# HGRN2 intra-chunk scores: levels below 32 computed in 32-by-32 diagonal blocks, with compact masks and one score tile shared by both head halves

A Trainium2 kernel in Tile, reviewed for correctness before it was run.

## The reference

~~~python
import jax, jax.numpy as jnp
from jax import lax
import numpy as np
D_MODEL = 2048
BATCH = 1
SEQ = 256
DEPTH = 1
CHUNK = 64
N_MEM = 256
HG_WIDTH = D_MODEL // 2
HG_KDIM = 128
HG_HEADS = HG_WIDTH // HG_KDIM
HG_VDIM = HG_WIDTH // HG_HEADS
LRU_WIDTH = D_MODEL // 2
LRU_BLOCKS = 8
LRU_BLOCK = LRU_WIDTH // LRU_BLOCKS
CONV_WIDTH = 4
LRU_C = 8.0
XA_HEADS = 4
XA_HEAD_DIM = D_MODEL // XA_HEADS
D_FF = 256 * ((8 * D_MODEL // 3 + 255) // 256)
N_BRANCH = 2
IN_COLS = 4 * HG_WIDTH + 2 * LRU_WIDTH + N_BRANCH * D_MODEL
EPS = 1e-6
kernel_name = 'hybrid_hgrn2_rglru_gated_merge_macaron'
def rms_norm(x, g):
    xf = x.astype(jnp.float32)
    y = xf * lax.rsqrt(jnp.mean(xf * xf, axis=-1, keepdims=True) + EPS)
    return (y * g.astype(jnp.float32)).astype(x.dtype)
def swiglu(h, w_up, w_down):
    gate, up = jnp.split(h @ w_up, 2, axis=-1)
    return (jax.nn.silu(gate) * up) @ w_down
def hgrn2_chunked(q, f_logit, v, lb):
    B, S, H, K = q.shape
    V = v.shape[-1]
    nc = S // CHUNK
    qf = jax.nn.silu(q.astype(jnp.float32))
    f = lb + (1.0 - lb) * jax.nn.sigmoid(f_logit.astype(jnp.float32))
    log_f = jnp.log(f)
    k = 1.0 - f
    vf = v.astype(jnp.float32)
    def to_chunks(t):
        return t.reshape(B, nc, CHUNK, H, t.shape[-1]).transpose(1, 0, 3, 2, 4)
    tri = jnp.tril(jnp.ones((CHUNK, CHUNK), dtype=bool))
    def step(state, inp):
        qc, kc, vc, gc = inp
        b = jnp.cumsum(gc, axis=2)
        o_inter = jnp.einsum('bhtk,bhkv->bhtv', qc * jnp.exp(b), state)
        rel = b[:, :, :, None, :] - b[:, :, None, :, :]
        decay = jnp.where(tri[None, None, :, :, None], jnp.exp(jnp.minimum(rel, 0.0)), 0.0)
        scores = jnp.einsum('bhtk,bhsk,bhtsk->bhts', qc, kc, decay)
        o_intra = jnp.einsum('bhts,bhsv->bhtv', scores, vc)
        b_last = b[:, :, -1, :]
        k_dec = kc * jnp.exp(b_last[:, :, None, :] - b)
        state = jnp.exp(b_last)[..., None] * state + jnp.einsum('bhsk,bhsv->bhkv', k_dec, vc)
        return state, o_inter + o_intra
    state0 = jnp.zeros((B, H, K, V), jnp.float32)
    _, o = lax.scan(step, state0, (to_chunks(qf), to_chunks(k), to_chunks(vf), to_chunks(log_f)))
    return o.transpose(1, 0, 3, 2, 4).reshape(B, S, H, V)
def rglru_branch(xb, gate, conv_w, conv_b, wa, ba, wx, bx, lam):
    B, S, W = xb.shape
    xp = jnp.pad(xb, ((0, 0), (CONV_WIDTH - 1, 0), (0, 0)))
    xc = conv_b
    for j in range(CONV_WIDTH):
        xc = xc + xp[:, CONV_WIDTH - 1 - j:CONV_WIDTH - 1 - j + S, :] * conv_w[j]
    blocks = xc.reshape(B, S, LRU_BLOCKS, LRU_BLOCK)
    r = jax.nn.sigmoid((jnp.einsum('bsnh,nhk->bsnk', blocks, wa).reshape(B, S, W) + ba).astype(jnp.float32))
    i = jax.nn.sigmoid((jnp.einsum('bsnh,nhk->bsnk', blocks, wx).reshape(B, S, W) + bx).astype(jnp.float32))
    log_a = LRU_C * r * jax.nn.log_sigmoid(lam.astype(jnp.float32))
    a = jnp.exp(log_a)
    mult = jnp.sqrt(-jnp.expm1(2.0 * log_a))
    mult = jnp.where((jnp.arange(S) == 0)[None, :, None], 1.0, mult)
    u = xc.astype(jnp.float32) * i * mult
    def combine(c1, c2):
        a1, b1 = c1
        a2, b2 = c2
        return (a1 * a2, a2 * b1 + b2)
    _, h = lax.associative_scan(combine, (a, u), axis=1)
    return (h * jax.nn.gelu(gate.astype(jnp.float32))).astype(xb.dtype)
def cross_attention(h, m, wq, wkv, wo):
    B, S, D = h.shape
    M = m.shape[1]
    q = (h @ wq).reshape(B, S, XA_HEADS, XA_HEAD_DIM)
    k, v = jnp.split(m @ wkv, 2, axis=-1)
    k = k.reshape(B, M, XA_HEADS, XA_HEAD_DIM)
    v = v.reshape(B, M, XA_HEADS, XA_HEAD_DIM)
    s = jnp.einsum('bshd,bmhd->bhsm', q, k).astype(jnp.float32) * (XA_HEAD_DIM ** -0.5)
    p = jax.nn.softmax(s, axis=-1).astype(v.dtype)
    o = jnp.einsum('bhsm,bmhd->bshd', p, v).reshape(B, S, D)
    return o @ wo
def setup_inputs(seed: int = 0) -> dict:
    key = jax.random.key(seed)
    ks = jax.random.split(key, 32)
    f32 = jnp.float32
    def nrm(k, shape, fan_in):
        return jax.random.normal(k, shape, f32) * (fan_in ** -0.5)
    def gain(k, shape):
        return 1.0 + 0.05 * jax.random.normal(k, shape, f32)
    def bias(k, shape):
        return 0.01 * jax.random.normal(k, shape, f32)
    u = jax.random.uniform(ks[16], (DEPTH, LRU_WIDTH), f32, minval=0.9, maxval=0.999)
    p = u ** (1.0 / LRU_C)
    lam = jnp.log(p) - jnp.log1p(-p)
    return {
        'x': jax.random.normal(ks[0], (BATCH, SEQ, D_MODEL), f32),
        'mem': jax.random.normal(ks[1], (BATCH, N_MEM, D_MODEL), f32),
        'ffn1_norm': gain(ks[2], (DEPTH, D_MODEL)),
        'ffn1_w_up': nrm(ks[3], (DEPTH, D_MODEL, 2 * D_FF), D_MODEL),
        'ffn1_w_down': nrm(ks[4], (DEPTH, D_FF, D_MODEL), D_FF),
        'mix_norm': gain(ks[5], (DEPTH, D_MODEL)),
        'w_in': nrm(ks[6], (DEPTH, D_MODEL, IN_COLS), D_MODEL),
        'b_gate': bias(ks[7], (DEPTH, N_BRANCH, D_MODEL)),
        'hgrn_lb_logits': 0.5 * jax.random.normal(ks[8], (DEPTH + 1, HG_WIDTH), f32),
        'hgrn_norm': gain(ks[9], (DEPTH, HG_WIDTH)),
        'conv_w': 0.5 * jax.random.normal(ks[10], (DEPTH, CONV_WIDTH, LRU_WIDTH), f32),
        'conv_b': bias(ks[11], (DEPTH, LRU_WIDTH)),
        'lru_wa': nrm(ks[12], (DEPTH, LRU_BLOCKS, LRU_BLOCK, LRU_BLOCK), LRU_BLOCK),
        'lru_ba': bias(ks[13], (DEPTH, LRU_WIDTH)),
        'lru_wx': nrm(ks[14], (DEPTH, LRU_BLOCKS, LRU_BLOCK, LRU_BLOCK), LRU_BLOCK),
        'lru_bx': bias(ks[15], (DEPTH, LRU_WIDTH)),
        'lru_lambda': lam,
        'w_branch_a': nrm(ks[17], (DEPTH, HG_WIDTH, D_MODEL), HG_WIDTH),
        'w_branch_b': nrm(ks[18], (DEPTH, LRU_WIDTH, D_MODEL), LRU_WIDTH),
        'w_out': nrm(ks[19], (DEPTH, D_MODEL, D_MODEL), D_MODEL),
        'xattn_norm': gain(ks[20], (DEPTH, D_MODEL)),
        'mem_norm': gain(ks[21], (DEPTH, D_MODEL)),
        'xattn_wq': nrm(ks[22], (DEPTH, D_MODEL, D_MODEL), D_MODEL),
        'xattn_wkv': nrm(ks[23], (DEPTH, D_MODEL, 2 * D_MODEL), D_MODEL),
        'xattn_wo': nrm(ks[24], (DEPTH, D_MODEL, D_MODEL), D_MODEL),
        'ffn2_norm': gain(ks[25], (DEPTH, D_MODEL)),
        'ffn2_w_up': nrm(ks[26], (DEPTH, D_MODEL, 2 * D_FF), D_MODEL),
        'ffn2_w_down': nrm(ks[27], (DEPTH, D_FF, D_MODEL), D_FF),
        'final_norm': gain(ks[28], (D_MODEL,)),
    }
def reference(x, mem, ffn1_norm, ffn1_w_up, ffn1_w_down, mix_norm, w_in, b_gate,
              hgrn_lb_logits, hgrn_norm, conv_w, conv_b, lru_wa, lru_ba, lru_wx, lru_bx,
              lru_lambda, w_branch_a, w_branch_b, w_out, xattn_norm, mem_norm, xattn_wq,
              xattn_wkv, xattn_wo, ffn2_norm, ffn2_w_up, ffn2_w_down, final_norm):
    B, S, D = x.shape
    lb_table = jnp.cumsum(jax.nn.softmax(hgrn_lb_logits.astype(jnp.float32), axis=0), axis=0)
    splits = [HG_WIDTH, 2 * HG_WIDTH, 3 * HG_WIDTH, 4 * HG_WIDTH,
              4 * HG_WIDTH + LRU_WIDTH, 4 * HG_WIDTH + 2 * LRU_WIDTH]
    for l in range(DEPTH):
        x = x + 0.5 * swiglu(rms_norm(x, ffn1_norm[l]), ffn1_w_up[l], ffn1_w_down[l])
        h = rms_norm(x, mix_norm[l])
        proj = h @ w_in[l]
        q_a, f_a, i_a, g_a, x_b, gate_b, gates = jnp.split(proj, splits, axis=-1)
        lb = lb_table[l].reshape(HG_HEADS, HG_KDIM)
        o_a = hgrn2_chunked(q_a.reshape(B, S, HG_HEADS, HG_KDIM),
                            f_a.reshape(B, S, HG_HEADS, HG_KDIM),
                            i_a.reshape(B, S, HG_HEADS, HG_VDIM), lb)
        o_a = rms_norm(o_a, hgrn_norm[l].reshape(HG_HEADS, HG_VDIM))
        y_a = (o_a.reshape(B, S, HG_WIDTH) * jax.nn.silu(g_a.astype(jnp.float32))).astype(x.dtype)
        y_b = rglru_branch(x_b, gate_b, conv_w[l], conv_b[l], lru_wa[l], lru_ba[l],
                           lru_wx[l], lru_bx[l], lru_lambda[l])
        g = jax.nn.sigmoid(gates.reshape(B, S, N_BRANCH, D) + b_gate[l])
        merged = g[:, :, 0, :] * (y_a @ w_branch_a[l]) + g[:, :, 1, :] * (y_b @ w_branch_b[l])
        x = x + merged @ w_out[l]
        x = x + cross_attention(rms_norm(x, xattn_norm[l]), rms_norm(mem, mem_norm[l]),
                                xattn_wq[l], xattn_wkv[l], xattn_wo[l])
        x = x + 0.5 * swiglu(rms_norm(x, ffn2_norm[l]), ffn2_w_up[l], ffn2_w_down[l])
    return rms_norm(x, final_norm)
_drawn_inputs = setup_inputs
def setup_inputs(seed=0):
    import zlib
    import numpy as np
    out = dict(_drawn_inputs(seed))
    spreads = {}
    factors = {'b_gate': 8.0,
     'hgrn_lb_logits': 3.172,
     'hgrn_norm': 3.807,
     'conv_b': 4.334,
     'lru_ba': 22.843,
     'lru_bx': 8.0,
     'xattn_norm': 8.0,
     'mem_norm': 8.0,
     'ffn2_norm': 2.937}
    for name, (base, spread) in spreads.items():
        noise = np.random.default_rng([zlib.crc32(name.encode()), seed]).standard_normal(out[name].shape)
        drawn = base * np.exp(spread * noise) if base else spread * noise
        out[name] = __import__('jax').numpy.asarray(drawn.astype(out[name].dtype))
    for name, factor in factors.items():
        out[name] = (out[name] * factor).astype(out[name].dtype)
    return out
~~~

## The kernel before

This version passed the check below.

Parts that the change does not touch are left out, as marked.

~~~python
from contextlib import ExitStack, contextmanager
from itertools import count
import concourse.bass as bass
import concourse.tile as tile
from concourse import mybir
from concourse._compat import with_exitstack
F32 = mybir.dt.float32
F32R = mybir.dt.float32r
ACT = mybir.ActivationFunctionType
ALU = mybir.AluOpType
P = 128
T = 256
D = 2048
KT = D // P
DFF = 5632
FT = DFF // P
NG = DFF // 512
EPS = 1e-6
HEADS = 4
HD = D // HEADS
LEVELS = [1, 2, 4, 8, 16, 32, 64]
BACC = {"dynamic_dma_scratch_size": 1024}
VEC = {}
_at = 0
for _name, _n in [
    ("ffn1_norm", 16), ("mix_norm", 16), ("xattn_norm", 16), ("mem_norm", 16),
    ("ffn2_norm", 16), ("hgrn_norm", 8), ("lb0", 8), ("lb1", 8), ("lam", 8), ("conv_w", 32),
    ("conv_b", 8), ("ba", 8), ("bx", 8),
    ("ident", P), ("masks", 64 * 5),
]:
    VEC[_name] = (_at, _n)
    _at += _n
NVEC = _at
PAD = 16
def ffn_order():
    out, down = [("plain", 0, p) for p in range(8)], [("down", 0, 1, c, 0) for c in range(4)]
    for g in range(1, NG):
        if g < 3:
            out += [(("mixed", "fast")[p % 2], g, p) for p in (0, 1, 2, 3, 5, 4, 7, 6)]
        else:
            out += [("mixed" if p in (0, 6) else "fast", g, p) for p in (1, 3, 0, 4, 2, 6, 5, 7)]
        if g > 2 and g % 2:
            down = [("down", g - 2, 2, c, b) for c in range(4) for b in (g - 2, g - 1)]
        n = 2 if g < 3 else 4
        out, down = out + down[:n], down[n:]
    return out + [("down", NG - 2, 2, c, b) for c in range(4) for b in (NG - 2, NG - 1)]
@with_exitstack
def block_kernel(ctx: ExitStack, tc: tile.TileContext, xT, xin, memT, vec, gfin, bgate, lruw, wu1, wd1, win, wv,
                 wg, wab, wout, wq, wk, wvm, wo, wu2, wd2, out_):
    nc = tc.nc
    pe, dve, act, sp = nc.tensor, nc.vector, nc.scalar, nc.sync
    def pool(name, bufs, **kw):
        return ctx.enter_context(tc.tile_pool(name=name, bufs=bufs, **kw))
    const = pool("const", 1)
    rawp = pool("raw", 3)
    hp = pool("h", 3)
    lp = pool("l", 3)
    slots = pool("slots", 24)
    small = pool("small", 2)
    psum = pool("psum", 8, space=bass.MemoryType.PSUM)
    scoped = {}
    @contextmanager
    def scope(**pools):
        with ExitStack() as inner:
            for name, bufs in pools.items():
                scoped[name] = inner.enter_context(tc.tile_pool(name=name, bufs=bufs, reuse_waits="tile"))
            yield
            scoped.clear()
    def slot(dt=F32, name="slot"):
        return slots.tile([P, 1024], dt, name=name, tag="slot")
    def t1(name="t1"):
        return scoped["tmp"].tile([P, T], F32, name=name, tag="t1")
    def bank(name="acc"):
        return psum.tile([P, 512], F32, name=name, tag="acc")
    vt = const.tile([P, NVEC], F32, name="vt")
    small_n = VEC["ident"][0]
    act.dma_start(vt[:, :small_n], vec[:, :small_n])
    def col(name, i=0, n=1):
        a = VEC[name][0] + i
        return vt[:, a:a + n]
    ones = const.tile([P, P], F32, name="ones")
    dve.memset(ones, 1.0)
    warm = bank("warm")
    for _ in range(16):
        pe.matmul(warm[:, :P], ones, ones, start=True, stop=True)
    eps = const.tile([P, 1], F32, name="eps")
    act.activation(eps, ones[:, :1], ACT.Copy, scale=EPS)
    xt = [const.tile([P, 4 * T], F32, name=f"x{q}") for q in range(4)]
    x = [xt[k // 4][:, (k % 4) * T:(k % 4 + 1) * T] for k in range(KT)]
    ident = col("ident", 0, P)
    done = {}
    def split(h, l, raw):
        done["high"] = act.activation(h, raw, ACT.Copy).ins
        dve.tensor_tensor(out=l, in0=raw, in1=h.bitcast(F32), op=ALU.subtract)
    def split_tiles():
        return hp.tile([P, 2048], F32R, name="h", tag="h"), lp.tile([P, 2048], F32R, name="l", tag="l")
    plan, ahead = [], []
    orders = dict.fromkeys(("ffn1", "ffn2"), ffn_order())
    def plan_ffn(name, wu, wd):
        for e in orders[name]:
            src = wd[e[4], e[3]] if e[0] == "down" else wu[e[1], e[2]]
            kind = "fast" if e[0] == "fast" else "added" if e[0] == "mixed" and e[1] > 2 else "plain"
            plan.append(((name,) + e, src, kind))
    def plan_columns(name, w, which):
# ... lines 105 to 128 left out
    def weights(*key):
        while plan and len(ahead) < 2:
# ... lines 131 to 136 left out
            if plan and plan[0][2] == "added":
                begun.append(begin_added(plan[0][1]))
            ahead.append((k, prepare(src, kind, 4 if i < 4 else 1)))
            if i in rest:
                rest[i]()
# ... lines 142 to 147 left out
    def begin_added(src):
        raw = rawp.tile([P, 2048], F32, name="raw", tag="raw")
        l = lp.tile([P, 2048], F32R, name="l", tag="l")
        sp.dma_start(raw, src)
        act.activation(l, raw, ACT.Copy, scale=-1.0)
        nc.gpsimd.dma_start(l, raw, accum_op=ALU.add)
        return raw, l
    def prepare(src, kind, cuts=1):
        if kind == "added":
            raw, l = begun.pop(0)
            h = hp.tile([P, 2048], F32R, name="h", tag="h")
            done["high"] = act.activation(h, raw, ACT.Copy).ins
            return h, l
        raw = rawp.tile([P, 2048], F32, name="raw", tag="raw")
# ... lines 162 to 169 left out
        td = scoped["td"].tile([P, 2048], F32, name="td", tag="td")
        two = [v[:, a:a + 1024].rearrange("p (i n) -> p i n", i=2) for v, a in ((td, 0), (raw, 512))]
        dve.tensor_tensor(out=two[0], in0=raw[:, None, :512].broadcast_to([P, 2, 512]), in1=two[1], op=ALU.subtract)
        dve.tensor_tensor(out=td[:, 1024:1536], in0=raw[:, 1024:1536], in1=td[:, :512], op=ALU.subtract)
        dve.tensor_tensor(out=td[:, 1536:], in0=raw[:, 1536:], in1=td[:, 1024:1536], op=ALU.subtract)
        h, l = split_tiles()
        split(h[:, 512:], l[:, 512:], raw[:, 512:])
        th = hp.tile([P, 2048], F32R, name="h", tag="h")
        tl = scoped["tl"].tile([P, 2048], F32R, name="tl", tag="tl")
# ... lines 179 to 181 left out
    def product(xs, w, late=()):
        acc = bank()
        h, l = w
        def high(ks):
            for k in ks:
                pe.matmul(acc, h[:, k * P:(k + 1) * P], xs[k], start=k == 0, stop=False)
        def low(ks):
            for k in ks:
                done["product"] = pe.matmul(acc[:, :T], l[:, k * P:(k + 1) * P], xs[k][:, :T], start=False,
                                            stop=k == KT - 1).ins
        high(range(KT - 4))
# ... lines 193 to 196 left out
        high(range(KT - 4, KT))
        low(range(KT - 4 if was_late else 0, KT))
        return acc
    def rows_product(accs, xs, w, k0, first, last):
        terms = [(xs[k0 + j], t, j) for j in range(4) for t in range(2)]
        h, l = ([v[:, j * 512:(j + 1) * 512] for j in range(4)] for v in w)
        for x, t, j in terms:
            pe.matmul(accs[t], x[:, t * P:][:, :P], h[j], start=first and j == 0, stop=False)
            pe.matmul(accs[t], x[:, T + t * P:][:, :P], h[j], start=False, stop=False)
        for x, t, j in terms:
            done["product"] = pe.matmul(accs[t], x[:, t * P:][:, :P], l[j], start=False, stop=last and j == 3).ins
    def flush(late):
        while late:
            late.pop(0)()
    def summed(acc, out=None, by=None):
        lo = t1("lo")
        act.activation(lo, acc[:, T:], ACT.Copy)
# ... lines 214 to 218 left out
    class Operands:
# ... lines 220 to 222 left out
        def new(self):
# ... lines 224 to 227 left out
            return t
        def add(self, src, gain=None):
            t = self.new()
            if gain is None:
# ... lines 232 to 245 left out
    class Squares:
        def __init__(self):
            self.ss = None
        def add(self, src):
            if self.ss is None:
                self.ss = small.tile([P, T], F32, name="ss", tag="ss")
# ... lines 252 to 256 left out
        def rstd(self):
# ... lines 258 to 261 left out
            r = small.tile([P, T], F32, name="rstd", tag="rstd", bufs=3)
            dve.reciprocal(out=r, in_=std)
            return r
        def rstd_tokens(self):
# ... lines 266 to 268 left out
            std = small.tile([P, 2], F32, name="stdt", tag="stdt")
            act.activation(std, acc[:, :2], ACT.Sqrt, bias=eps, scale=1.0 / D)
            r = small.tile([P, 2], F32, name="rtok", tag="rtok")
            dve.reciprocal(out=r, in_=std)
            return r
    FFN_POOLS = dict(td=1, tl=1, ev=1, hd=1)
    class TokenSquares:
        def __init__(self):
            self.ss = small.tile([P, 8 + PAD], F32, name="sst", tag="sst")[:, :8]
        def add(self, c, ts=range(2)):
            for t in ts:
                name = "hd" if "hd" in scoped else "tmp2"
                junk = scoped[name].tile([P, 512], F32, name="junk", tag=name)
                act.activation(junk, xt[c][:, t * 512:(t + 1) * 512], ACT.Square,
                               accum_out=self.ss[:, t * 4 + c:t * 4 + c + 1])
        def rstd_tokens(self, ts=range(2)):
            std = small.tile([P, 2], F32, name="stdt", tag="stdt")
            r = small.tile([P, 2], F32, name="rtok", tag="rtok")
# ... lines 287 to 293 left out
    def root_ready(x):
        root = small.tile([P, 1], F32, name="root", tag="root")
        act.activation(root, x[:, :1], ACT.Abs)
        act.activation(root, root, ACT.Sqrt)
    def by_feature(r):
# ... lines 299 to 304 left out
        o = small.tile([P, T], F32, name="rstd", tag="rstd", bufs=3)
# ... lines 306 to 317 left out
    BOTH = [2, 4]
    xd = []
    def operand_pairs(src, gain, q, xg, out):
# ... lines 321 to 335 left out
        def sums():
            s = slot(name="xs")
            for i, ((h, l), less) in enumerate(out):
                a = [xg[:, i * 512 + j * P:][:, :P] for j in range(4)]
                def made(h, l, n, at, terms):
                    o = [s[:, at + j * P:][:, :P] for j in range(n)]
                    for j, (x, y, op) in enumerate(terms(o)):
# ... lines 343 to 353 left out
    def three(products):
# ... lines 355 to 357 left out
        for acc, (ah, al), (bh, bl), _, stop in products:
            pe.matmul(acc, ah, bl, start=False, stop=stop)
    def part(pair, i, n):
        return [v[:, i * n:(i + 1) * n] for v in pair]
    PRODUCTS = {
# ... lines 363 to 366 left out
    def ffn(name, pairs, sq, then, begin=(), sums=()):
# ... lines 368 to 398 left out
        for at, e in enumerate(order):
# ... lines 400 to 402 left out
            if kind != "down":
# ... lines 404 to 416 left out
                if ends or last:
                    if ends or kind == "plain":
                        ev = scoped["ev"].tile([P, 2048], F32, name="ev", tag="ev")
# ... lines 420 to 423 left out
                if ends:
                    act.activation(e0, accs[0], ACT.Copy)
                    dve.tensor_tensor(out=e1, in0=accs[5], in1=e0, op=ALU.add)
                    dve.tensor_tensor(out=e2, in0=accs[4], in1=e1, op=ALU.add)
                if last:
                    if kind == "plain":
                        activate(e0, accs[0], accs[1], 0)
                        activate(e3, accs[3], accs[2], 1)
                    else:
                        for o, n, x in ((e0, 1, e0), (e1, 3, e1), (e1, 2, e1)):
                            dve.tensor_tensor(out=o, in0=accs[n], in1=x, op=ALU.add)
# ... lines 435 to 437 left out
                        activate(e3, e3, e2, 1)
                    late.append((4 if g else 2, lambda g=g, hid=(e0, e3): turn(g, hid)))
            else:
                first, n, c, block = e[1:]
                if block == first:
                    accs["down"] = [bank(), bank()]
                for t in range(2):
                    products = []
                    for k in range(4):
                        a = hids[2 * block + k // 2][:, k % 2 * 512:][:, :512]
                        products.append((accs["down"][t], (a[:, t * P:][:, :P], a[:, T + t * P:][:, :P]),
                                         part(w, k, 512), block == first and k == 0, block == first + n - 1 and k == 3))
                    three(products)
                    if block == first + n - 1:
# ... lines 452 to 481 left out
    for i in range(2):
        rest[4 + i] = lambda i=i: head_residual(i)
    for q, i in enumerate((3, 7, 8, 9)):
        rest[i] = lambda q=q: sums1[q]()
    par = const.tile([P, 96], F32, name="par")
    lb, oml, c8, nc8 = (par[:, i * 8:(i + 1) * 8] for i in range(4))
    w = [par[:, 32 + i * 8:40 + i * 8] for i in range(8)]
    def parameters():
        l0, l1, lam = col("lb0", 0, 8), col("lb1", 0, 8), col("lam", 0, 8)
        dve.tensor_tensor(out=w[0], in0=l0, in1=l1, op=ALU.max)
        dve.tensor_tensor(out=w[1], in0=l0, in1=w[0], op=ALU.subtract)
# ... lines 493 to 500 left out
        act.activation(w[3], w[3], ACT.Exp, scale=-1.0)
        dve.tensor_scalar(out=w[4], in0=w[3], scalar1=2.0, scalar2=None, op0=ALU.add)
        dve.reciprocal(out=w[4], in_=w[4])
        dve.tensor_tensor(out=w[4], in0=w[3], in1=w[4], op=ALU.mult)
        dve.tensor_tensor(out=w[5], in0=w[4], in1=w[4], op=ALU.mult)
        dve.tensor_scalar(out=w[6], in0=w[5], scalar1=1.0 / 19, scalar2=None, op0=ALU.mult)
        for k in range(8, 0, -1):
            dve.scalar_tensor_tensor(out=w[6], in0=w[6], scalar=1.0 / (2 * k + 1), in1=w[5],
                                     op0=ALU.add, op1=ALU.mult)
        dve.scalar_tensor_tensor(out=w[6], in0=w[6], scalar=1.0, in1=w[4], op0=ALU.add, op1=ALU.mult)
        dve.tensor_scalar(out=w[7], in0=lam, scalar1=0.0, scalar2=None, op0=ALU.min)
        dve.scalar_tensor_tensor(out=w[7], in0=w[6], scalar=-2.0, in1=w[7], op0=ALU.mult, op1=ALU.add)
        dve.tensor_scalar(out=c8, in0=w[7], scalar1=8.0, scalar2=None, op0=ALU.mult)
        dve.tensor_scalar(out=nc8, in0=w[7], scalar1=-8.0, scalar2=None, op0=ALU.mult)
    xs2, sq2 = Operands(), TokenSquares()
    late2 = []
    def to_mix(c, t):
# ... lines 518 to 525 left out
        if c < 3:
            normed(xs2, c, "mix_norm")
        else:
            late2.append(lambda: normed(xs2, c, "mix_norm"))
    with scope(**FFN_POOLS):
        ffn("ffn1", pairs1, sq1, to_mix)
    middle = ExitStack()
    middle.enter_context(scope(tmp=8, tmp2=2, scores=1, extra=2))
    xs = xs2.tiles
    side = []
    def pump(n):
        while n > 0 and side:
            try:
                with tc.issue_after(done["product"]):
                    n -= n if next(side[0]) else 1
            except StopIteration:
                side.pop(0)
    def heads(t):
        return t.rearrange("p (h t) -> p h t", h=4)
    Q, F, G, XB, GB = ({} for _ in range(5))
    v = [scoped["extra"].tile([P, 1024], F32, name=f"v{t}", tag="extra") for t in range(2)]
    rs = {}
    def proj(i):
# ... lines 549 to 552 left out
        return acc
    def unit_silu(to, base, i):
        hf, h = divmod(i, 4)
        if h == 0:
            to[hf] = slot(name="silu")
        s = summed(proj(base + i), by=rs["f"])
        o = heads(to[hf])[:, h]
        act.activation(o, s, ACT.Sigmoid)
        dve.tensor_tensor(out=o, in0=o, in1=s, op=ALU.mult)
    def unit_f(i):
        hf, h = divmod(i, 4)
        if h == 0:
            F[hf] = slot(name="f")
        s = summed(proj(8 + i), by=rs["f"])
        o = heads(F[hf])[:, h]
        act.activation(s, s, ACT.Sigmoid)
        dve.tensor_scalar(out=o, in0=s, scalar1=oml[:, i:i + 1], scalar2=lb[:, i:i + 1], op0=ALU.mult, op1=ALU.add)
    def unit_plain(to, base, i):
        hf, h = divmod(i, 4)
        if h == 0:
            to[hf] = slot(name="plain")
        summed(proj(base + i), out=heads(to[hf])[:, h], by=rs["f"])
    vacc = {}
    def unit_v(g, kq):
        if kq == 0:
            vacc[g] = [bank(), bank()]
        rows_product(vacc[g], xs, weights("v", g, kq), 4 * kq, kq == 0, kq == 3)
        if kq == 3:
            for t in range(2):
                act.activation(v[t][:, g * 512:(g + 1) * 512], vacc[g][t], ACT.Copy, scale=rs["t"][:, t:t + 1])
    gates = {}
    def unit_gate(g, kq):
        if kq == 0:
            vacc["gate", g] = [bank(), bank()]
            if g % 2 == 0:
                vacc["bias"] = slot(name="bgate")
                sp.dma_start(vacc["bias"], bgate[:, g * 512:(g + 2) * 512])
        accs = vacc["gate", g]
        rows_product(accs, xs, weights("gate", g, kq), 4 * kq, kq == 0, kq == 3)
        if kq == 3:
            o = gates[g] = slot(name="gate")
            for t in range(2):
                dve.scalar_tensor_tensor(out=o[:, t * 512:(t + 1) * 512], in0=accs[t], scalar=rs["t"][:, t:t + 1],
                                         in1=vacc["bias"][:, g % 2 * 512:][:, :512], op0=ALU.mult, op1=ALU.add)
            act.activation(o, o, ACT.Sigmoid)
    Y = {}
    def hgrn(hf):
        q, f = Q[hf], F[hf]
        kk = slot(name="k")
        dve.tensor_scalar(out=kk, in0=f, scalar1=-1.0, scalar2=1.0, op0=ALU.mult, op1=ALU.add)
        yield True
        S = scoped["scores"].tile([P, 3 * 512], F32, name="S", tag="S")
        Sv = S.rearrange("p (g h t) -> p g h t", g=3, h=4)
        qv, kv = heads(q), heads(kk)
        for g in range(2):
            acc = bank()
            for h in range(4):
                pe.matmul(acc[:, h * P:(h + 1) * P], kv[:, h, g * P:(g + 1) * P], qv[:, h, g * P:(g + 1) * P],
                          start=True, stop=True)
            dve.tensor_tensor(out=Sv[:, g], in0=acc.rearrange("p (h t) -> p h t", h=4),
                              in1=ident[:, None, :].broadcast_to([P, 4, P]), op=ALU.mult)
            yield
        dve.tensor_tensor(out=q, in0=q, in1=f, op=ALU.mult)
        yield True
        tots = slot(name="tots")
        tot, at = f, 0
        for li, n in enumerate(LEVELS):
            acc = bank()
            if n >= 32:
                for g in range(2):
                    for h in range(4):
                        i = g * 4 + h
                        for a in range(0, P, 2 * n):
                            s = g * P + a
                            pe.matmul(acc[a:a + n, i * n:(i + 1) * n], kv[:, h, s:s + n], qv[:, h, s + n:s + 2 * n],
                                      start=True, stop=True)
                for a in range(0, P, 2 * n):
                    act.activation(S[a:a + n, :1024].rearrange("p (i t) -> p i t", t=P)[:, :, a + n:a + 2 * n],
                                   acc[a:a + n, :8 * n].rearrange("p (i n) -> p i n", n=n), ACT.Copy)
                yield
            for g in range(2 if n < 32 else 0):
                for h in range(4):
                    i = g * 4 + h
                    r = qv[:, h, g * P:(g + 1) * P].rearrange("p (j two n) -> p j two n", two=2, n=n)[:, :, 1]
                    pe.matmul(acc[:, i * 64:(i + 1) * 64], kv[:, h, g * P:(g + 1) * P], r, start=True, stop=True)
            if n < 32:
                part = scoped["tmp2"].tile([P, 512], F32, name="part", tag="part")
                dve.tensor_tensor(out=part.rearrange("p (i t) -> p i t", i=8),
                                  in0=acc.rearrange("p (i t) -> p i t", i=8),
                                  in1=col("masks", li * 64, 64)[:, None, :].broadcast_to([P, 8, 64]), op=ALU.mult)
                yield
                to = S[:, :1024].rearrange("p (i two n) -> p i two n", two=2, n=n)[:, :, 1]
                dve.tensor_tensor(out=to, in0=to, in1=part.rearrange("p (i n) -> p i n", n=n), op=ALU.add)
                yield
            pairs = tot.rearrange("p (j two) -> p j two", two=2)
            for t, side_of, by in ((q, 1, 0), (kk, 0, 1)):
                o = t.rearrange("p (j two n) -> p j two n", two=2, n=n)[:, :, side_of]
                dve.tensor_tensor(out=o, in0=o, in1=pairs[:, :, by:by + 1].broadcast_to([P, 512 // n, n]), op=ALU.mult)
                yield by == 1
            if n < 64:
                new = tots[:, at:at + 512 // n]
                at += 512 // n
                dve.tensor_tensor(out=new, in0=pairs[:, :, 0], in1=pairs[:, :, 1], op=ALU.mult)
                tot = new
        acc = bank()
        for h in range(4):
            pe.matmul(acc[:, h * P:(h + 1) * P], kv[:, h, :P], qv[:, h, P:], start=True, stop=True)
        act.activation(S[:, 1024:], acc, ACT.Copy)
        yield True
        y = Y["a", hf] = slot(name="ya")
        for pair in range(2):
            os, squares = [], []
            for z in range(2):
                h = pair * 2 + z
                c = (hf * 4 + h) * P
                o = bank()
                pe.matmul(o[:, :T], v[0][:, c:c + P], Sv[:, ::2, h, :], start=True, stop=False)
                pe.matmul(o[:, P:T], v[1][:, c:c + P], Sv[:, 1, h, :], start=False, stop=True)
                os.append(o)
                s = t1("osq")
                act.activation(s, o[:, :T], ACT.Square)
                squares.append(s)
            yield True
            ss = bank()
            for z in range(2):
                pe.matmul(ss[:, z * T:(z + 1) * T], ones, squares[z], start=True, stop=True)
            std = scoped["tmp2"].tile([P, 512], F32, name="ostd", tag="part")
            act.activation(std, ss, ACT.Sqrt, bias=eps, scale=1.0 / P)
            yield
            for z in range(2):
                h = pair * 2 + z
                o = heads(y)[:, h]
                r = std[:, z * T:(z + 1) * T]
                dve.reciprocal(out=r, in_=r)
                dve.tensor_tensor(out=o, in0=os[z][:, :T], in1=r, op=ALU.mult)
                dve.scalar_tensor_tensor(out=o, in0=o, scalar=col("hgrn_norm", hf * 4 + h), in1=heads(G[hf])[:, h],
                                         op0=ALU.mult, op1=ALU.mult)
                yield
    def lru(hf):
        xb = heads(XB[hf])
# ... lines 693 to 695 left out
        for n in range(4):
            b = hf * 4 + n
            o = heads(xc)[:, n]
            act.activation(o, xb[:, n], ACT.Identity, bias=col("conv_b", b), scale=col("conv_w", b))
            for j in range(1, 4):
                dve.scalar_tensor_tensor(out=o[:, j:], in0=xb[:, n, :T - j], scalar=col("conv_w", j * 8 + b),
                                         in1=o[:, j:], op0=ALU.mult, op1=ALU.add)
            yield
        yield True
        for to, wi, bias in ((r, 0, "ba"), (i, 4, "bx")):
            for n in range(4):
                if n % 2 == 0:
                    acc = bank()
                o = acc[:, n % 2 * T:][:, :T]
                pe.matmul(o, lw[:, (wi + n) * P:(wi + n + 1) * P], heads(xc)[:, n], start=True, stop=True)
                act.activation(heads(to)[:, n], o, ACT.Sigmoid, bias=col(bias, hf * 4 + n))
        for n in range(4):
            b = hf * 4 + n
# ... lines 714 to 717 left out
        dve.scalar_tensor_tensor(out=m, in0=m, scalar=1.0, in1=r, op0=ALU.add, op1=ALU.mult)
        yield
        act.activation(m, m, ACT.Sqrt)
        dve.memset(heads(m)[:, :, 0:1], 1.0)
        dve.memset(heads(a)[:, :, 0:1], 0.0)
        dve.tensor_tensor(out=xc, in0=xc, in1=i, op=ALU.mult)
        yield
        dve.tensor_tensor(out=xc, in0=xc, in1=m, op=ALU.mult)
        yield
        dve.tensor_tensor_scan(out=r, data0=a, data1=xc, initial=0.0, op0=ALU.mult, op1=ALU.add)
        yield
        yield
        y = Y["b", hf] = slot(name="yb")
        act.activation(GB[hf], GB[hf], ACT.Gelu_apprx_tanh)
        dve.tensor_tensor(out=y, in0=r, in1=GB[hf], op=ALU.mult)
        yield
    units = []
    for hf in range(2):
# ... lines 736 to 738 left out
        units += [lambda i=i: unit_silu(G, 16, i) for i in range(hf * 4, hf * 4 + 4)]
        units += [lambda hf=hf: side.append(hgrn(hf)) or True]
    for hf in range(2):
        units += [lambda i=i: unit_plain(XB, 24, i) for i in range(hf * 4, hf * 4 + 4)]
        units += [lambda i=i: unit_plain(GB, 32, i) for i in range(hf * 4, hf * 4 + 4)]
        units += [lambda hf=hf: side.append(lru(hf)) or True]
    for g in range(8):
        if g == 6:
            units += [lambda: side.append(branch_a()) or True]
        units += [lambda g=g, kq=kq: unit_gate(g, kq) for kq in range(4)]
    ys = Operands()
    def branch_a():
        for h in range(8):
            ys.add(heads(Y["a", h // 4])[:, h % 4])
            yield
    for u in units:
        if not u():
# ... lines 756 to 774 left out
    for g in range(8):
        accs.append([bank(), bank()])
        for kq in range(2):
            rows_product(accs[-1], ys.tiles[8 * (g % 2):], weights("ab", g, kq), 4 * kq, kq == 0, kq == 1)
# ... lines 779 to 787 left out
    for c in range(4):
        accs = [bank(), bank()]
        for kq in range(4):
            rows_product(accs, merged.tiles, weights("out", c, kq), 4 * kq, kq == 0, kq == 3)
# ... lines 792 to 799 left out
    for m in range(KT):
        acc = product(xs3.tiles, weights("q", m), late)
        if m == 0:
            rstd = by_feature(sq3.rstd_tokens())
            dve.tensor_scalar(out=rstd, in0=rstd, scalar1=HD ** -0.5, scalar2=None, op0=ALU.mult)
        qs.add(summed(acc, by=rstd))
        for i in range(2 * m, 2 * m + 2) if m < 4 else (m + 4,) if m < 12 else ():
            if i % 4 == 0:
                mt = slot(name="mem")
                sp.dma_start(mt, memT[:, i * T:(i + 4) * T])
            mk = heads(mt)[:, i % 4]
            ms.add(mk, col("mem_norm", i))
            sqm.add(mk)
    ks = Operands()
# ... lines 814 to 819 left out
    def scores(h):
        p = slot(name="p")
        pv = p.rearrange("p (t m) -> p t m", t=4)
        for t in range(2):
            acc = bank()
            for j in range(4):
                d = h * 4 + j
                a, b = t * P, T + t * P
                pe.matmul(acc, qs.tiles[d][:, a:a + P], ks.tiles[d], start=(j == 0), stop=False)
                pe.matmul(acc[:, :T], qs.tiles[d][:, b:b + P], ks.tiles[d][:, :T], start=False, stop=(j == 3))
            s = summed(acc, out=pv[:, t])
            st = small.tile([P, 4], F32, name="st", tag="st", bufs=4)
            dve.tensor_reduce(out=st[:, 0:1], in_=s, axis=mybir.AxisListType.X, op=ALU.max)
            dve.tensor_scalar(out=st[:, 1:2], in0=st[:, 0:1], scalar1=-1.0, scalar2=None, op0=ALU.mult)
            act.activation(s, s, ACT.Exp, bias=st[:, 1:2], accum_out=st[:, 2:3])
            dve.reciprocal(out=st[:, 3:4], in_=st[:, 2:3])
            dve.tensor_scalar(out=s, in0=s, scalar1=st[:, 3:4], scalar2=None, op0=ALU.mult)
            yield
        acc = bank()
        for mt in range(2):
            for t in range(2):
                pe.transpose(acc[:, mt * T + t * P:][:, :P], pv[:, t, mt * P:(mt + 1) * P], ident)
        ps = slot(F32R, "ps")
        psv = ps.rearrange("p (m t) -> p m t", m=2)
        av = acc.rearrange("p (m t) -> p m t", m=2)
        act.activation(psv[:, :, :T], av, ACT.Copy)
        dve.tensor_tensor(out=psv[:, :, T:], in0=av, in1=psv[:, :, :T].bitcast(F32), op=ALU.subtract)
        probs[h] = ps
        yield
    side += [scores(h) for h in range(HEADS)]
    vs = {}
    for g in range(4):
        accs = [bank(), bank()]
        for kq in range(4):
            rows_product(accs, ms.tiles, weights("mv", g, kq), 4 * kq, kq == 0, kq == 3)
            pump(1)
        for t in range(2):
            s = slot(F32R, "vs")
            f = scoped["tmp2"].tile([P, 512], F32, name="vf", tag="part")
            act.activation(f, accs[t], ACT.Copy, scale=rmtok[:, t:t + 1])
            act.activation(s[:, :512], f, ACT.Copy)
            dve.tensor_tensor(out=s[:, 512:], in0=f, in1=s[:, :512].bitcast(F32), op=ALU.subtract)
            vs[g, t] = s
    pump(1 << 30)
    os = Operands()
    for h in range(HEADS):
        for j in range(4):
            acc = bank()
            for t in range(2):
                ps = probs[h][:, t * 512:(t + 1) * 512]
                s = vs[h, t]
                pe.matmul(acc, s[:, j * P:(j + 1) * P], ps, start=(t == 0), stop=False)
                pe.matmul(acc[:, :T], s[:, 512 + j * P:512 + (j + 1) * P], ps[:, :T], start=False, stop=(t == 1))
            os.add(summed(acc))
    pairs2, sums2, sq4 = [], [], TokenSquares()
# ... lines 875 to 880 left out
    for c in range(4):
        accs = [bank(), bank()]
        for kq in range(4):
            rows_product(accs, os.tiles, weights("o", c, kq), 4 * kq, kq == 0, kq == 3)
# ... lines 885 to 891 left out
    def to_out(c, t):
# ... lines 893 to 902 left out
        if c == 3:
            r = sq5.rstd_tokens([t])[:, t:t + 1]
            dve.scalar_tensor_tensor(out=y[3], in0=y[3], scalar=r, in1=g, op0=ALU.mult, op1=ALU.mult)
            act.activation(y[0], y[0], ACT.Copy, scale=r)
            dve.tensor_scalar(out=y[2], in0=y[2], scalar1=r, scalar2=None, op0=ALU.mult)
            act.activation(y[1], y[1], ACT.Copy, scale=r)
            for i, q in ((3, sp), (0, act), (2, sp), (1, act)):
                q.dma_start(out_[t * P:(t + 1) * P, i * 512:(i + 1) * 512], y[i])
    with scope(**FFN_POOLS):
        ffn("ffn2", pairs2, sq4, to_out, late, sums2)
def _layout(inputs):
    import numpy as np
    a = {k: np.asarray(v) for k, v in inputs.items()}
    def columns(w):
        k, m = w.shape
        return np.ascontiguousarray(w.reshape(k // P, P, m // P, P).transpose(2, 1, 0, 3)).reshape(m // P, P, k)
    def rows(w):
        m = w.shape[1]
        w = w.reshape(-1, 4, P, m // 512, 512).transpose(3, 0, 2, 1, 4)
        return np.ascontiguousarray(w).reshape(m // 512, -1, P, 2048)
    def up(w):
        w = w.reshape(8, 2, P, 2, NG, 512)[:, :, :, ::-1]
        return np.ascontiguousarray(w.transpose(4, 0, 2, 1, 3, 5)).reshape(NG, 8, P, 2048)
    def down(w):
        w = w.reshape(NG, 4, P, 4, 512)
        return np.ascontiguousarray(w.transpose(0, 3, 2, 1, 4)).reshape(NG, 4, P, 2048)
    def by_turns(u, v):
        return np.ascontiguousarray(np.stack([t.reshape(-1, 4, 512) for t in (u, v)], axis=2)).reshape(-1, 2 * D)
    def features(t):
        return np.ascontiguousarray(t[0].T.reshape(KT, P, T).transpose(1, 0, 2)).reshape(P, KT * T)
    def vector(t):
        return t.reshape(-1, P).T
    vec = np.zeros((P, NVEC), np.float32)
    def put(name, t):
        at, n = VEC[name]
        vec[:, at:at + n] = t
    for name in ("ffn1_norm", "mix_norm", "xattn_norm", "mem_norm", "ffn2_norm", "hgrn_norm", "conv_w", "conv_b"):
        put(name, vector(a[name][0]))
    put("lb0", vector(a["hgrn_lb_logits"][0]))
    put("lb1", vector(a["hgrn_lb_logits"][1]))
    put("ba", vector(a["lru_ba"][0]))
    put("bx", vector(a["lru_bx"][0]))
    put("lam", vector(a["lru_lambda"][0]))
    put("ident", np.eye(P, dtype=np.float32))
    s, t = np.arange(P)[:, None], np.arange(64)[None, :]
    put("masks", np.concatenate([(s // n == 2 * (t // n)) for n in LEVELS[:5]], axis=1).astype(np.float32))
    w = a["w_in"][0]
    win = columns(np.concatenate([w[:, :2048], w[:, 3072:6144]], axis=1))
    wg = rows(by_turns(w[:, 6144:8192], w[:, 8192:]))
    bgate = by_turns(*(np.broadcast_to(b, (P, D)) for b in a["b_gate"][0]))
    lruw = np.stack([a["lru_wa"][0].reshape(2, 4, P, P), a["lru_wx"][0].reshape(2, 4, P, P)], axis=1)
    lruw = lruw.transpose(3, 0, 1, 2, 4)
    wab = rows(by_turns(a["w_branch_a"][0], a["w_branch_b"][0]))
    wkv = a["xattn_wkv"][0]
    return {
        "xT": features(a["x"]), "xin": np.ascontiguousarray(a["x"][0]), "memT": features(a["mem"]), "vec": vec,
        "gfin": np.ascontiguousarray(np.broadcast_to(a["final_norm"], (P, D))),
        "bgate": bgate,
        "lruw": np.ascontiguousarray(lruw).reshape(P, 16 * P),
        "wu1": up(a["ffn1_w_up"][0]), "wd1": down(a["ffn1_w_down"][0]),
        "win": win, "wv": rows(w[:, 2048:3072]), "wg": wg, "wab": wab, "wout": rows(a["w_out"][0]),
        "wq": columns(a["xattn_wq"][0]), "wk": columns(wkv[:, :D]), "wvm": rows(wkv[:, D:]),
        "wo": rows(a["xattn_wo"][0]),
        "wu2": up(a["ffn2_w_up"][0]), "wd2": down(a["ffn2_w_down"][0]),
    }
def kernel(**inputs):
    import numpy as np
    import concourse.bacc as bacc
    from concourse.bass_utils import run_bass_kernel_spmd
    arrays = _layout(inputs)
    nc = bacc.Bacc("TRN2", target_bir_lowering=False, num_devices=1, **BACC)
    args = [
        nc.dram_tensor(n, t.shape, mybir.dt.from_np(t.dtype), kind="ExternalInput").ap() for n, t in arrays.items()
    ]
    args.append(nc.dram_tensor("out", (T, D), F32, kind="ExternalOutput").ap())
    with tile.TileContext(nc) as tc:
        block_kernel(tc, *args)
    r = run_bass_kernel_spmd(nc, [arrays], core_ids=[0])
    return unlayout(np.asarray(r.results[0]["out"]))
def unlayout(o):
    return o.reshape(1, T, D)
~~~

## The change

The levels 1 to 16 of the hierarchical score computation, and the diagonal itself, only ever keep pairs that lie inside one 32-token block. The change therefore multiplies 32-token blocks, places each block's result on its own 32 PSUM partitions, and accumulates in a compact `own` tile of 256 columns instead of the first 1024 columns of `S`. After level 16 the diagonal blocks are copied into `S`. `S` is now allocated and zeroed once, because the blocks below the diagonal are never written. The mask table shrinks from 320 to 112 columns, which cuts vector work.

~~~diff
--- before.py
+++ after.py
@@ -25,9 +25,9 @@
 for _name, _n in [
     ("ffn1_norm", 16), ("mix_norm", 16), ("xattn_norm", 16), ("mem_norm", 16),
     ("ffn2_norm", 16), ("hgrn_norm", 8), ("lb0", 8), ("lb1", 8), ("lam", 8), ("conv_w", 32),
     ("conv_b", 8), ("ba", 8), ("bx", 8),
-    ("ident", P), ("masks", 64 * 5),
+    ("ident", P), ("masks", 32 + 16 * 5),
 ]:
     VEC[_name] = (_at, _n)
     _at += _n
 NVEC = _at
@@ -595,31 +595,41 @@
                 dve.scalar_tensor_tensor(out=o[:, t * 512:(t + 1) * 512], in0=accs[t], scalar=rs["t"][:, t:t + 1],
                                          in1=vacc["bias"][:, g % 2 * 512:][:, :512], op0=ALU.mult, op1=ALU.add)
             act.activation(o, o, ACT.Sigmoid)
     Y = {}
+    S = scoped["scores"].tile([P, 3 * 512], F32, name="S", tag="S")
+    dve.memset(S[:, :1024], 0.0)
     def hgrn(hf):
         q, f = Q[hf], F[hf]
         kk = slot(name="k")
         dve.tensor_scalar(out=kk, in0=f, scalar1=-1.0, scalar2=1.0, op0=ALU.mult, op1=ALU.add)
         yield True
-        S = scoped["scores"].tile([P, 3 * 512], F32, name="S", tag="S")
         Sv = S.rearrange("p (g h t) -> p g h t", g=3, h=4)
         qv, kv = heads(q), heads(kk)
-        for g in range(2):
-            acc = bank()
-            for h in range(4):
-                pe.matmul(acc[:, h * P:(h + 1) * P], kv[:, h, g * P:(g + 1) * P], qv[:, h, g * P:(g + 1) * P],
-                          start=True, stop=True)
-            dve.tensor_tensor(out=Sv[:, g], in0=acc.rearrange("p (h t) -> p h t", h=4),
-                              in1=ident[:, None, :].broadcast_to([P, 4, P]), op=ALU.mult)
-            yield
+        own = t1("own")
+        def within(n, out):
+            acc, wide = bank(), 16 if n else 32
+            for i in range(8):
+                for b in range(4):
+                    at = i // 4 * P + b * 32
+                    r = qv[:, i % 4, at:at + 32]
+                    if n:
+                        r = r.rearrange("p (j two n) -> p j two n", two=2, n=n)[:, :, 1]
+                    pe.matmul(acc[b * 32:(b + 1) * 32, i * wide:(i + 1) * wide], kv[:, i % 4, at:at + 32], r,
+                              start=True, stop=True)
+            m = col("masks", 32 + 16 * (n.bit_length() - 1), 16) if n else col("masks", 0, 32)
+            dve.tensor_tensor(out=out.rearrange("p (i t) -> p i t", i=8),
+                              in0=acc[:, :8 * wide].rearrange("p (i t) -> p i t", i=8),
+                              in1=m[:, None, :].broadcast_to([P, 8, wide]), op=ALU.mult)
+        within(0, own)
+        yield
         dve.tensor_tensor(out=q, in0=q, in1=f, op=ALU.mult)
         yield True
         tots = slot(name="tots")
         tot, at = f, 0
-        for li, n in enumerate(LEVELS):
-            acc = bank()
+        for n in LEVELS:
             if n >= 32:
+                acc = bank()
                 for g in range(2):
                     for h in range(4):
                         i = g * 4 + h
                         for a in range(0, P, 2 * n):
@@ -629,21 +639,18 @@
                 for a in range(0, P, 2 * n):
                     act.activation(S[a:a + n, :1024].rearrange("p (i t) -> p i t", t=P)[:, :, a + n:a + 2 * n],
                                    acc[a:a + n, :8 * n].rearrange("p (i n) -> p i n", n=n), ACT.Copy)
                 yield
-            for g in range(2 if n < 32 else 0):
-                for h in range(4):
-                    i = g * 4 + h
-                    r = qv[:, h, g * P:(g + 1) * P].rearrange("p (j two n) -> p j two n", two=2, n=n)[:, :, 1]
-                    pe.matmul(acc[:, i * 64:(i + 1) * 64], kv[:, h, g * P:(g + 1) * P], r, start=True, stop=True)
-            if n < 32:
-                part = scoped["tmp2"].tile([P, 512], F32, name="part", tag="part")
-                dve.tensor_tensor(out=part.rearrange("p (i t) -> p i t", i=8),
-                                  in0=acc.rearrange("p (i t) -> p i t", i=8),
-                                  in1=col("masks", li * 64, 64)[:, None, :].broadcast_to([P, 8, 64]), op=ALU.mult)
+            else:
+                part = t1("part")[:, :P]
+                within(n, part)
                 yield
-                to = S[:, :1024].rearrange("p (i two n) -> p i two n", two=2, n=n)[:, :, 1]
+                to = own.rearrange("p (i two n) -> p i two n", two=2, n=n)[:, :, 1]
                 dve.tensor_tensor(out=to, in0=to, in1=part.rearrange("p (i n) -> p i n", n=n), op=ALU.add)
+                if n == 16:
+                    for a in range(0, P, 32):
+                        act.activation(S[a:a + 32, :1024].rearrange("p (i t) -> p i t", t=P)[:, :, a:a + 32],
+                                       own[a:a + 32].rearrange("p (i t) -> p i t", t=32), ACT.Copy)
                 yield
             pairs = tot.rearrange("p (j two) -> p j two", two=2)
             for t, side_of, by in ((q, 1, 0), (kk, 0, 1)):
                 o = t.rearrange("p (j two n) -> p j two n", two=2, n=n)[:, :, side_of]
@@ -943,10 +950,11 @@
     put("ba", vector(a["lru_ba"][0]))
     put("bx", vector(a["lru_bx"][0]))
     put("lam", vector(a["lru_lambda"][0]))
     put("ident", np.eye(P, dtype=np.float32))
-    s, t = np.arange(P)[:, None], np.arange(64)[None, :]
-    put("masks", np.concatenate([(s // n == 2 * (t // n)) for n in LEVELS[:5]], axis=1).astype(np.float32))
+    s, t = np.arange(P)[:, None] % 32, np.arange(32)[None, :]
+    masks = [s == t] + [s // n == 2 * (t[:, :16] // n) for n in LEVELS[:5]]
+    put("masks", np.concatenate(masks, axis=1).astype(np.float32))
     w = a["w_in"][0]
     win = columns(np.concatenate([w[:, :2048], w[:, 3072:6144]], axis=1))
     wg = rows(by_turns(w[:, 6144:8192], w[:, 8192:]))
     bgate = by_turns(*(np.broadcast_to(b, (P, D)) for b in a["b_gate"][0]))
~~~

## The check

The check is the build for the chip, then a run in the instruction-level simulator with its race detector on. The run must end, and the outputs must be finite and agree with the reference within bounds. The ways it can end:

A. it passes
B. a data race: two accesses to the same memory (SBUF, PSUM or DRAM) that nothing orders, a PSUM bank conflict among them
C. a semaphore race: a wait that different increments can meet, or an increment or clear that is not ordered with a wait and can change what the wait sees
D. deadlock or hang: instructions wait on each other for ever, whether the build finds the cycle, the simulator stops, or the run times out
E. NaN or inf turns up in an output or on the way
F. wrong values: finite, but they differ from the reference by more than the check allows
G. a read of memory that was never written or still holds another tile's data, or an access out of bounds
H. the build refuses the kernel: no space, an operand or instruction that the hardware rules do not allow, or a check of the builder such as low-precision accumulation
I. the chip stops the program with an error

## The review, before the run

**Index algebra.** In `within`, `at = i // 4 * P + b * 32` with i = 4g + h selects head h, group g, block b. The output `acc[b * 32:(b + 1) * 32, i * wide:(i + 1) * wide]` has M = 32 and N = 32 for the diagonal, or N = 16 for a level. All four quadrants and all `8 * wide` columns are written (256 or 128, inside a 512-column bank) before the vector read of `acc[:, :8 * wide]`. No PSUM cell is read unwritten.

**Masks.** The width 32 + 16·5 = 112 matches the list in `_layout`. The offset `32 + 16 * (n.bit_length() - 1)` gives 32, 48, 64, 80, 96 for n = 1, 2, 4, 8, 16. With `s % 32`, the test `s // n == 2 * (t // n)` keeps the even partner of odd block j. That pair spans 2n ≤ 32 tokens, so the smaller block loses nothing.

**Compact accumulation.** The `own` view `p (i two n)` taken at `[:, :, 1]` has 256/(2n) groups of n. `part` has 128/n groups of n, with matching order (32i + 2nj + n + r against 16i + nj + r). `within(0, own)` runs before `q` is multiplied by `f`, as the old identity step did. Each level still multiplies before `q` and `kk` are updated.

**Coverage of `S`.** The diagonal 32-blocks come from `own`. Level 32 writes block pairs (0,1) and (2,3), and level 64 writes rows 0–63 against columns 64–127. The blocks below the diagonal hold the memset zeros and are never overwritten in either half. `S[:, 1024:]` is rewritten in full each time before it is read. Nothing stale or unwritten reaches `Sv[:, ::2, h, :]`.

**Ordering on shared `S`.** The second half's scalar-engine writes must follow the first half's matmul reads. This is now a WAR dependency within one tile instead of a slot release, and Tile tracks both. The memset and the later partial writes are ordinary WAW. Generators run one after another through `side[0]`, so the two halves are not interleaved in program order.

**Slots.** `own` holds one of eight `t1` slots from the diagonal step to the level-16 copies. Beside it in program order are one `part` and about two tiles of a projection unit. The `osq` pairs come after `own` is finished. Four or five of eight are live, so no cycle over slots appears. PSUM banks fall from two to one in the diagonal step, and each bank is consumed inside `within`. There is one yield fewer, so each `hgrn` generator finishes slightly earlier; this leaves only a small chance of disturbing the 24-slot pool.

**PSUM flags.** Every matmul in `within` has `start=True, stop=True`, on disjoint columns of its quadrant. The Trainium skill's page on PSUM says a starting matmul clears written-bits over the bank and quadrants, not data. No group accumulates across these matmuls, so clearing harms nothing. Each output is exactly one quadrant.

**Partition starts.** The place that deserves the least trust is the matmul output at partitions 32 and 96. The old level-32 code used only starts 0 and 64. The skill's TensorE page lists 0/32/64/96 as column-tile starts and reports a 16-tile packing, which must reach column 96. A builder that infers the position more narrowly would refuse it, and no shown line rules that out. The scalar-engine copies at `a` = 32 and 96 cover 32 partitions each, with input and output starting on the same partition.

**Numerics.** Operands stay fp32, masking multiplies finite values, and the sums kept are the same as before.

**Smaller points.** `part` stays a local name, `acc` is defined before the uses that remain, and the mask vector's layout and reads both go through `VEC`. SBUF use falls slightly.

Chances: A 0.72, B 0.02, C 0.01, D 0.04, E 0.01, F 0.04, G 0.02, H 0.13, I 0.01.

Forecast: A

## The result

The version passed the check. It also gave the right result on a Trainium2 chip.

## Why

The version passed the check and gave the right result on a chip. No run with a part left out is shown, so the broken variants below are argued from the code and were not run.

**Zeros in the shared tile.** In each 128-by-128 block of `S[:, :1024]`, the level-16 copies write the four 32-by-32 diagonal blocks. Level 32 writes rows 0–31 against columns 32–63 and rows 64–95 against columns 96–127. Level 64 writes rows 0–63 against columns 64–127.

The six blocks below the diagonal are written only by `dve.memset(S[:, :1024], 0.0)`, and the output matmuls read them through `Sv[:, ::2, h, :]` and `Sv[:, 1, h, :]`. The memset and the hoisted allocation belong together. Had the `tile` call stayed inside `hgrn` with no memset there, those matmuls would have read bytes that the tile never received. The old code had no such gap, because its diagonal product with `ident` wrote all of the first 1024 columns.

**Reuse by the second half.** One tile now serves both trips of `hgrn`. `pump` advances only `side[0]`, so in code order the first half's matmul reads of `Sv` come before the second half's writes. Tile then sees an ordinary write after read within one tile. No later write touches a block below the diagonal, so the zeros last. Columns 1024 and up are rewritten whole by `act.activation(S[:, 1024:], acc, ACT.Copy)` in each half.

**Masks.** Each 32-row block needs the same local mask, which `np.arange(P)[:, None] % 32` supplies. Without `% 32`, rows 32–127 would never meet `s == t` for `t` below 32, and three quarters of the diagonal would vanish. The compact level test `s // n == 2 * (t[:, :16] // n)` selects source block 2j for target block 2j+1. The offset `32 + 16 * (n.bit_length() - 1)` gives 32, 48, 64, 80 and 96, which fills the 112 columns exactly.

**Compact layout.** A level below 32 pairs tokens inside a span of 2n, at most 32, aligned to 2n. A 32-token block therefore holds every pair the old 128-row product kept. Each head and group owns 32 columns of `own`, a multiple of 2n, so `"p (i two n) -> p i two n"` never straddles two owners. `part` has the matching 128/n groups.

**Order inside a level.** `within(0, own)` stands before `q` is multiplied by `f`. Each `within(n, part)` stands before the updates of `q` and `kk`. Moving either past its update would put an extra decay factor into the scores.

**PSUM.** For each block `b`, eight matmuls write disjoint columns of one quadrant, all with `start=True, stop=True`. A later start clears written-bits but not data, and nothing accumulates afterwards. The old code already put several started products in one bank. Output starts 32 and 96 are new for these products; the build took them and the chip gave right values.

**Slots.** `own` holds one of eight `t1` slots across many yields while projection units take others. The build found no cycle. The evidence does not settle how many slots were free at the tightest point, nor whether the change saves time.

## On a chip

By the Trainium skill's page "PSUM — Partial Sum Buffer", two engines on one bank and quadrant at once raise an error on the chip and can spoil data, so matmuls and reads from PSUM on one bank and quadrant have to be ordered. The check counts a PSUM bank conflict as a data race, and the chip run adds the real timing. Here that run gave the right result. How often it was repeated is not shown.

## The review in hindsight

The forecast was right. The deciding step was "Coverage of `S`": it listed which blocks each level writes, assigned the rest to "the memset zeros", and checked that they "are never overwritten in either half". The order of the two halves through `side[0]`, with Tile's tracking of the write after read, answered the remaining risk of sharing the tile.

The mask offsets were worked out as numbers and the `own` and `part` index formulas were written out; both agree with the code.

The largest doubt, 0.13 on a build refusal, chiefly over output starts 32 and 96, was kept although the review itself cited the rule that lists 0/32/64/96 as legal starts. Each output there covers exactly 32 partitions, so the rule for the chip was met; what stayed open was whether the builder accepts such starts, which no printed line settles. The slot count, "Four or five of eight", is an estimate from program order, not a proof.

## What to carry to other kernels

When a change stops writing some region of a tile, list which instruction now writes each block and which reads cover all of it. A one-time memset can serve only if the tile is also allocated once and no later write puts a nonzero value into the part that must stay zero. When a product is cut into partition blocks, check that masks use the position inside the block, that every kept pair lies within one block, and that each output start is a legal 32-partition column tile.
